# A change to a kernel

A Trainium2 kernel in Tile. Each change is traced through the code before it is run; then its result is given, and at the end why.

## The inputs

From the reference program:

~~~python
D_MODEL = 2048
BATCH = 1
SEQ = 256
DEPTH = 1
GRID_W = 64
CTX_LEN = 256
N_MOD = 6
SSD_HEAD_DIM = 64
SSD_HEADS = 32
SSD_WIDTH = SSD_HEADS * SSD_HEAD_DIM
SSD_GROUPS = 4
SSD_HPG = SSD_HEADS // SSD_GROUPS
SSD_STATE = 128
SSD_BC = SSD_GROUPS * SSD_STATE
SSD_CHUNK = 128
CONV_W = 4
CONV_PAD_LEFT = 2
LRU_WIDTH = D_MODEL
LRU_HEADS = 16
LRU_HEAD_DIM = LRU_WIDTH // LRU_HEADS
LRU_C = 8.0
FFN_HIDDEN = ((8 * D_MODEL + 2) // 3 + 255) // 256 * 256
IN_SIZES = (SSD_WIDTH, SSD_WIDTH, SSD_BC, SSD_BC, 2 * SSD_HEADS, LRU_WIDTH, LRU_WIDTH)
IN_COLS = sum(IN_SIZES)
IN_SPLITS = tuple(int(s) for s in np.cumsum(IN_SIZES)[:-1])
EPS = 1e-6
kernel_name = "hybrid_ssd_rglru_prefix_dit_block"
_first_inputs = setup_inputs
_narrow_inputs = setup_inputs
~~~

The reference program's inputs, by name, type and shape:

~~~text
x: float32 [1, 256, 2048]
c: float32 [1, 2048]
ctx: float32 [1, 256, 2048]
c_ctx: float32 [2048]
w_ada: float32 [1, 2048, 12288]
b_ada: float32 [1, 12288]
norm_mix: float32 [1, 2048]
norm_ffn: float32 [1, 2048]
w_in: float32 [1, 2048, 9280]
ssd_conv_w: float32 [1, 4, 3072]
ssd_conv_b: float32 [1, 3072]
ssd_dt_bias: float32 [1, 2, 32]
ssd_a_log: float32 [1, 2, 32]
ssd_d: float32 [1, 32]
ssd_norm: float32 [1, 2048]
w_out_ssd: float32 [1, 2048, 2048]
lru_conv_w: float32 [1, 4, 2048]
lru_conv_b: float32 [1, 2048]
lru_w_a: float32 [1, 2, 16, 128, 128]
lru_b_a: float32 [1, 2, 2048]
lru_w_x: float32 [1, 2, 16, 128, 128]
lru_b_x: float32 [1, 2, 2048]
lru_lambda: float32 [1, 2, 2048]
w_out_lru: float32 [1, 2048, 2048]
w_gate: float32 [1, 2048, 4096]
b_gate: float32 [1, 4096]
w_o: float32 [1, 2048, 2048]
ffn_w13: float32 [1, 2048, 11264]
ffn_w2: float32 [1, 5632, 2048]
final_norm: float32 [2048]
~~~

## The kernel

This version passes the check below. Parts that the changes do not touch are left out, as marked.

~~~python
# ... lines 1 to 3 stand in the diff
from concourse import mybir
from concourse._compat import with_exitstack
F32 = mybir.dt.float32
F32R = mybir.dt.float32r
AF = mybir.ActivationFunctionType
ALU = mybir.AluOpType
PSUM = bass.MemoryType.PSUM
P = 128
D = 2048
KT = D // P
T = 256
NH = 32
NG = 4
GRID_W = 64
ROWS = T // GRID_W
FH = 5632
FT = FH // P
# ... lines 21 to 26 stand in the diff
    ("lba", 32), ("lbx", 32), ("lam", 32), ("bgate", 32), ("c", 16), ("cc", 16),
]
COL = {}
_n = 0
for _k, _w in _COLS:
    COL[_k] = _n
# ... lines 33 to 46 stand in the diff
    cp = ctx.enter_context(tc.tile_pool(name="cp", bufs=1))
    wp = ctx.enter_context(tc.tile_pool(name="wp", bufs=4))
    tp = ctx.enter_context(tc.tile_pool(name="tp", bufs=2))
    big = ctx.enter_context(tc.tile_pool(name="big", bufs=1))
    pp = ctx.enter_context(tc.tile_pool(name="pp", bufs=2, space=PSUM))
    V = cp.tile([P, NCOL], F32, name="V")
    nc.sync.dma_start(V, vec)
    K = cp.tile([P, 3 * P + 2], F32, name="K")
    nc.sync.dma_start(K, cst)
    ident, mU, mL, sel = K[:, 0:P], K[:, P:2 * P], K[:, 2 * P:3 * P], K[:, 3 * P:3 * P + 2]
    DV = cp.tile([64, 2], F32, name="DV")
# ... lines 58 to 63 stand in the diff
    def col(name, i=0, n=1):
        o = COL[name] + i
        return V[:, o:o + n]
    T1 = big.tile([P, KT, 2 * T], F32R, name="T1")
    T2 = big.tile([P, KT, 2 * T], F32R, name="T2")
    yD = tc.dram_tile([KT, P, T], F32, name="yD")
# ... lines 70 to 75 stand in the diff
        return ps_tile("mm", name, 3)
    def lru_ps(name):
        return ps_tile("lru", name, 2)
    def ssd_ps(name):
        return ps_tile("ssd", name, 3)
# ... lines 81 to 87 stand in the diff
        dve.tensor_tensor(b, a, a, ALU.mult)
        dve.tensor_scalar(c, b, 1.0 / 17, None, ALU.mult)
        for k in (15, 13, 11, 9, 7, 5, 3):
            dve.scalar_tensor_tensor(c, c, 1.0 / k, b, ALU.add, ALU.mult)
        dve.scalar_tensor_tensor(a, c, 1.0, a, ALU.add, ALU.mult)
        dve.tensor_scalar(b, x, 0.0, None, ALU.max)
        dve.scalar_tensor_tensor(dst, a, 2.0, b, ALU.mult, ALU.add)
    def prep(job):
        job.w = []
        for k0 in range(0, job.kts, KP):
            n = min(KP, job.kts - k0)
            raw = wp.tile([P, KP, P], F32, tag="raw", name="raw", bufs=4)
            nc.sync.dma_start(raw[:, :n, :job.m], job.src[:, k0:k0 + n, :])
            if job.m < P:
                dve.memset(raw[:, :n, job.m:], 0.0)
            h = wp.tile([P, KP, P], F32R, tag="wh", name="wh", bufs=4)
            l = wp.tile([P, KP, P], F32R, tag="wl", name="wl", bufs=4)
# ... lines 105 to 110 stand in the diff
        for k in range(job.kts):
            h, l = job.w[k // KP]
            wh, wl = h[:, k % KP, :], l[:, k % KP, :]
            s, e = k == 0, k == last
            if job.mode == "both":
                pe.matmul(ps, wh, T1[:, k, :], start=s, stop=False)
                pe.matmul(ps, wh, T2[:, k, :], start=False, stop=False)
                pe.matmul(ps, wl, T1[:, k, :], start=False, stop=e)
            elif job.mode == "lat":
                pe.matmul(ps[:, :T], wh, T1[:, k, :T], start=s, stop=False)
                pe.matmul(ps[:, :T], wh, T2[:, k, :T], start=False, stop=False)
                pe.matmul(ps[:, :T], wl, T1[:, k, :T], start=False, stop=e)
            else:
                a = job.act(k)
                pe.matmul(ps, wh, a, start=s, stop=False, skip_group_check=True)
# ... lines 126 to 139 stand in the diff
        dve.tensor_tensor(t, ps[:, :T], t, ALU.add)
        return t
    def split(dst, src):
        act.copy(dst[:, :T], src)
# ... lines 144 to 206 stand in the diff
            act.copy(pad[:, 1, 2:2 + T], ps[:, T:])
        else:
            act.copy(pad[:, :nseq, 2:2 + T], ps[:, :nseq * T].rearrange("p (s t) -> p s t", s=nseq))
# ... lines 210 to 218 stand in the diff
    def gate_job(n):
# ... lines 220 to 281 stand in the diff
        wt = sd["wt"] = dk.tile([P, 7, 64], F32, name="wt")
        dec = sd["dec"] = dk.tile([P, 64], F32, name="dec")
        with tc.tile_pool(name="dp", bufs=1) as dp:
            x, t0, t1, t2, dt = (dp.tile([64, 2 * T], F32, name=f"dt{i}") for i in range(5))
# ... lines 286 to 292 stand in the diff
            on = ones[:64]
            o2 = t0
            dve.memset(o2, 1.0)
            ac = dp.tile([64, T], F32, name="ac")
            ex = dp.tile([64, P + T], F32, name="ex")
            f, b = slice(0, 32), slice(32, 64)
            def scan(o, i, n, pr):
                dve.tensor_tensor_scan(o, o2[pr, :n], i, 0.0, ALU.mult, ALU.add)
# ... lines 301 to 304 left out
            dve.memset(ex, 0.0)
            scan(ex[f, 0:P - 1][:, ::-1], da[f, 1:P][:, ::-1], P - 1, f)
            scan(ex[b, 1:P], da[b, P:2 * P - 1], P - 1, b)
            scan(ex[f, P:P + T - 1][:, ::-1], da[f, T + 1:2 * T][:, ::-1], T - 1, f)
            scan(ex[b, P + 1:P + T], da[b, T:2 * T - 1], T - 1, b)
# ... lines 310 to 316 stand in the diff
            pt = ssd_ps("pt")
            for i, src in enumerate((dt[:, 0:P], dt[:, P:T], ac[:, 0:P], ac[:, P:T],
                                     ex[:, 0:P], ex[:, P:2 * P], ex[:, 2 * P:])):
                pe.transpose(pt[:, 64 * i:64 * i + 64], src, ident[:64, :64])
            act.copy(wt.rearrange("p a b -> p (a b)"), pt[:, :7 * 64])
            dg = dp.tile([64, 64], F32, name="dg")
            dve.tensor_scalar(dg[f], ident[f, :64], ac[f, P - 1:P], None, ALU.mult)
# ... lines 324 to 335 stand in the diff
        def f(ps):
            gp = sd["gp"]
            Cm = sd["C"] = gp.tile([P, T], F32, tag="C", name="Cm", bufs=2)
            conv(ps, Cm.unsqueeze(1), col("cw", 4 * (20 + g), 4), col("cb", 20 + g), 1)
            sd["XS"] = gp.tile([P, 4, 2 * T], F32, tag="XS", name="XS", bufs=2)
        return f
    def xs_evac(g, t):
        def f(ps):
# ... lines 344 to 429 stand in the diff
                    for e in range(2):
# ... lines 431 to 485 stand in the diff
            act.activation(acc, t, AF.Square)
        else:
            act.activation(q, t, AF.Square)
            dve.tensor_tensor(acc, acc, q, ALU.add)
    def total_rstd(acc, name):
# ... lines 491 to 549 stand in the diff
            t = halves(ps, "wo")
# ... lines 551 to 574 stand in the diff
    def ffn_jobs(n):
# ... lines 576 to 606 stand in the diff
        return np.asarray(inputs[n])
    def ktiles(w):
        k, n = w.shape
        return w.reshape(k // P, P, n // P, P).transpose(2, 1, 0, 3)
    def chan(v, *lead):
        v = np.asarray(v)
        return v.reshape(-1, P).T
    w_in = a("w_in")[0]
    z, xs, bc, dt, xr, yr = np.split(w_in, [2048, 4096, 5120, 5184, 7232], axis=1)
    w_ada = a("w_ada")[0]
    sh, sc = w_ada[:, :D], w_ada[:, D:2 * D]
    def ada(w):
# ... lines 619 to 634 left out
    x = a("x")[0].T.reshape(KT, P, T)
    cx = a("ctx")[0].T.reshape(KT, P, T)
    wa, wx = a("lru_w_a")[0], a("lru_w_x")[0]
    return [
        np.concatenate([x, cx], axis=2).transpose(1, 0, 2),
# ... lines 640 to 646 stand in the diff
        ktiles(a("ffn_w13")[0]), ktiles(a("ffn_w2")[0]),
    ]
def kernel(**inputs):
    import numpy as _np
    import concourse.bacc as _bacc
    import concourse.tile as _tile
    from concourse import mybir as _mybir
# ... lines 654 to 656 left out
    for i, a in enumerate(_layout(inputs)):
        a = _np.ascontiguousarray(a)
        arrays[f"in_{i}_dram"] = a
        args.append(nc.dram_tensor(f"in_{i}_dram", a.shape, _mybir.dt.from_np(a.dtype), kind="ExternalInput").ap())
    args.append(nc.dram_tensor("out_0_dram", (P, KT, T), F32, kind="ExternalOutput").ap())
# ... lines 662 to 666 left out
~~~

## The check

Each version is built for the chip and then run in the instruction-level simulator with its race detector on. The run must end, and the outputs must be finite and agree with the reference within bounds. A version can fail by a data race, a semaphore race, a deadlock, NaN or inf, wrong values, a read of memory that it has not written, or a refusal by the build. The simulator fills memory that was never written with NaN and refuses most reads of bytes that still belong to an earlier tile. Tile gives a tile its slot at its first write; tiles of one tag take their slots in the order in which the code first writes them, while other ready work may be reordered; a deadlock over slots is found when the kernel is built.

## Change 1, to the kernel above

~~~diff
--- before.py
+++ after.py
@@ -1,3 +1,4 @@
+from collections import deque
 from contextlib import ExitStack
 import concourse.bass as bass
 import concourse.tile as tile
@@ -21,6 +22,7 @@
 EPS = 1e-6
 LRU_C = 8.0
 KP = 8
+N0 = 7
 _COLS = [
     ("nmix", 16), ("nffn", 16), ("fnorm", 16), ("ssdn", 16), ("bada", 96),
     ("cw", 96), ("cb", 24), ("dsk", 16), ("lcw", 64), ("lcb", 16),
@@ -33,14 +35,15 @@
     _n += _w
 NCOL = _n
 class Job:
-    def __init__(self, src, kts, mode, act, evac, m=P):
+    def __init__(self, src, kts, mode, act, evac, m=P, pre=None):
         self.src, self.kts, self.mode, self.act, self.evac, self.m = src, kts, mode, act, evac, m
+        self.pre = pre
         self.w = None
 @with_exitstack
 def hybrid_block(
     ctx: ExitStack, tc: tile.TileContext,
     xT, crow, vec, dtv, cst, w_ada_m, w_ada_r,
-    w_xr, w_xs, w_bc, w_dt, w_yr, w_z, w_gate, lru_w, w_os, w_ol, w_o, w13, w2, out,
+    w_x0, w_xr, w_xs, w_bc, w_dt, w_yr, w_z, w_gate, lru_w, w_os, w_ol, w_o, w13, w2, out,
 ):
     nc = tc.nc
     act, dve, pe = nc.scalar, nc.vector, nc.tensor
@@ -58,6 +61,7 @@
     nc.sync.dma_start(DV, dtv)
     ones = cp.tile([P, P], F32, name="ones")
     dve.memset(ones, 1.0)
+    junk = cp.tile([P, 1], F32, name="junk")
     epsb = cp.tile([P, 2], F32, name="epsb")
     dve.memset(epsb[:, 0:1], EPS)
     dve.memset(epsb[:, 1:2], 1e-30)
@@ -70,6 +74,13 @@
     rD = tc.dram_tile([KT, P, T], F32, name="rD")
     gD = tc.dram_tile([2 * KT, P, T], F32, name="gD")
     acD = tc.dram_tile([2, 2, NH, P], F32, name="acD")
+    prev = [None]
+    def fn(dst, src, func, **kw):
+        i = act.activation(dst, src, func, **kw).ins
+        if prev[0] is not None:
+            tc.add_manual_dep(i, prev[0].name, mybir.DependencyInfo(
+                mybir.DependencyClass.NoSync, mybir.DependencyReason.DATA), reason="table order")
+        prev[0] = i
     def ps_tile(tag, name, bufs):
         return pp.tile([P, 2 * T], F32, tag=tag, name=name, bufs=bufs)
     def mm_ps(name):
@@ -81,7 +92,7 @@
     def log1p_exp(dst, x, tmp):
         a, b, c = tmp
         dve.scalar_tensor_tensor(a, x, -1.0, x, ALU.mult, ALU.min)
-        act.activation(a, a, AF.Exp)
+        fn(a, a, AF.Exp)
         dve.tensor_scalar(b, a, 2.0, None, ALU.add)
         dve.reciprocal(c, b)
         dve.tensor_tensor(a, a, c, ALU.mult)
@@ -105,6 +116,8 @@
             act.copy(h[:, :n], raw[:, :n])
             dve.tensor_sub(l[:, :n], raw[:, :n], h[:, :n].bitcast(F32))
             job.w.append((h, l))
+        if job.pre:
+            job.pre()
     def product(job):
         ps = mm_ps("ps")
         last = job.kts - 1
@@ -126,14 +139,25 @@
                 pe.matmul(ps[:, T:], wl, a[:, :T], start=False, stop=e, skip_group_check=True)
         job.w = None
         job.evac(ps)
-    def run(jobs, ahead=2):
-        for j in jobs[:ahead]:
-            if j.w is None:
-                prep(j)
+    bg = deque()
+    def run(jobs, ahead=2, after=(), ada=(), every=1):
+        line = list(jobs) + list(after)
+        ada = deque(ada)
         for i, j in enumerate(jobs):
-            if i + ahead < len(jobs) and jobs[i + ahead].w is None:
-                prep(jobs[i + ahead])
+            for a in line[i:i + ahead + 1]:
+                if a.w is None:
+                    prep(a)
             product(j)
+            if i % every == every - 1 and ada:
+                ada_rest(ada.popleft())
+            for _ in range(2 if len(bg) > 7 else 1):
+                if bg:
+                    bg.popleft()()
+        for n in ada:
+            ada_rest(n)
+    def flush():
+        while bg:
+            bg.popleft()()
     def halves(ps, name):
         t = tp.tile([P, T], F32, tag="hv", name=name, bufs=4)
         act.copy(t, ps[:, T:])
@@ -144,63 +168,96 @@
         dve.tensor_sub(dst[:, T:], src, dst[:, :T].bitcast(F32))
     def rstd_of(ps, n, name):
         r = tp.tile([P, n], F32, tag="rstd", name=name, bufs=1)
-        act.activation(r, ps[:, :n], AF.Sqrt, bias=epsb[:, 0:1], scale=1.0 / D)
+        fn(r, ps[:, :n], AF.Sqrt, bias=epsb[:, 0:1], scale=1.0 / D)
         dve.reciprocal(r, r)
         return r
     MA = cp.tile([P, 4, KT], F32, name="MA")
-    SL = cp.tile([P, 32], F32, name="SL")
+    SL = cp.tile([P, 3, 32], F32, name="SL")
     with tc.tile_pool(name="st", bufs=1) as sp:
         X = sp.tile([P, KT, 2 * T], F32, name="X")
         for q in range(4):
             nc.sync.dma_start(X[:, 4 * q:4 * q + 4, :], xT[:, 4 * q:4 * q + 4, :])
         C = sp.tile([P, KT, 32], F32, name="C")
         dve.memset(C, 0.0)
-        act.activation(C[:, :, 0], col("c", 0, KT), AF.Silu)
-        act.activation(C[:, :, 1], col("cc", 0, KT), AF.Silu)
+        fn(C[:, :, 0], col("c", 0, KT), AF.Silu)
+        fn(C[:, :, 1], col("cc", 0, KT), AF.Silu)
         lt = [sp.tile([P, 32], F32, name=f"lt{i}") for i in range(4)]
         dve.tensor_scalar(lt[3], col("lam", 0, 32), -1.0, None, ALU.mult)
-        log1p_exp(SL, lt[3], lt[:3])
-        dve.tensor_scalar(SL, SL, -LRU_C, None, ALU.mult)
-        ssq = lru_ps("ssq")
-        for k in range(KT):
+        log1p_exp(lt[3], lt[3], lt[:3])
+        for i, m in enumerate((-LRU_C, -2 * LRU_C, LRU_C)):
+            dve.tensor_scalar(SL[:, i, :], lt[3], m, None, ALU.mult)
+        acc = sp.tile([P, 2 * T], F32, name="acc")
+        act.activation(acc, X[:, 0, :], AF.Square)
+        for k in range(1, KT):
             sq = sp.tile([P, 2 * T], F32, tag="sq", name="sq", bufs=2)
             act.activation(sq, X[:, k, :], AF.Square)
-            pe.matmul(ssq, ones, sq, start=k == 0, stop=k == KT - 1)
+            dve.tensor_tensor(acc, acc, sq, ALU.add)
+        ssq = lru_ps("ssq")
+        pe.matmul(ssq, ones, acc, start=True, stop=True)
         r1 = rstd_of(ssq, 2 * T, "r1")
-        for k in range(KT):
-            dve.tensor_tensor(X[:, k, :], X[:, k, :], r1, ALU.mult)
-        for j in range(KT):
-            pa = ssd_ps("pa")
+        ras = {}
+        def ada_mix(j):
+            pa = lru_ps("pa")
             for q in range(4):
-                w = sp.tile([P, 4, 2 * P], F32, tag="wa", name="wa", bufs=5)
+                w = sp.tile([P, 4, 2 * P], F32, tag="wa", name="wa", bufs=7)
                 nc.sync.dma_start(w, w_ada_m[j, :, 4 * q:4 * q + 4, :])
                 for g in range(4):
                     pe.matmul(pa[32 * g:32 * g + 32, :2 * P], C[:, 4 * q + g, :], w[:, g, :],
                               start=q == 0, stop=q == 3, tile_position=(0, 32 * g))
-            ra = sp.tile([P, 2 * P], F32, tag="ra", name="ra", bufs=2)
+            ra = ras[j] = sp.tile([P, 2 * P], F32, tag="ra", name="ra", bufs=3)
             act.copy(ra, pa[:, :2 * P])
+        def modulated(j):
+            dve.tensor_tensor(X[:, j, :], X[:, j, :], r1, ALU.mult)
+            ra = ras.pop(j)
             pb = lru_ps("pb")
-            pe.matmul(pb[:, 0:2], ra[:, :P], sel, start=True, stop=True)
-            pe.matmul(pb[:, 2:4], ra[:, P:], sel, start=True, stop=True)
-            dve.tensor_scalar(MA[:, 2:4, j], pb[:, 2:4], col("bada", j), None, ALU.add)
-            dve.tensor_scalar(MA[:, 0:2, j], pb[:, 0:2], col("bada", KT + j), 1.0, ALU.add, ALU.add)
-            dve.tensor_scalar(MA[:, 0:2, j], MA[:, 0:2, j], col("nmix", j), None, ALU.mult)
-            tt = sp.tile([P, 2 * T], F32, tag="tt", name="tt", bufs=2)
+            pe.transpose(pb[:, :P], ra[:, :P], ident)
+            pe.transpose(pb[:, P:2 * P], ra[:, P:], ident)
+            m = sp.tile([P, 2, 2], F32, tag="m", name="m", bufs=2)
+            dve.tensor_reduce(m, pb[:, :2 * P].rearrange("p (s g w) -> p s w g", s=2, g=4)[:, :, 0:2, :],
+                              mybir.AxisListType.X, ALU.add)
+            dve.tensor_scalar(MA[:, 2:4, j], m[:, 1, :], col("bada", j), None, ALU.add)
+            dve.tensor_scalar(m[:, 0, :], m[:, 0, :], col("bada", KT + j), 1.0, ALU.add, ALU.add)
+            dve.tensor_scalar(MA[:, 0:2, j], m[:, 0, :], col("nmix", j), None, ALU.mult)
+            tt = sp.tile([P, 2 * T], F32, tag="sq", name="tt", bufs=2)
             for s in range(2):
                 sl = slice(s * T, s * T + T)
                 sc, sh = MA[:, s, j:j + 1], MA[:, 2 + s, j:j + 1]
                 act.activation(T1[:, j, sl], X[:, j, sl], AF.Identity, bias=sh, scale=sc)
                 dve.tensor_scalar(tt[:, sl], X[:, j, sl], sc, sh, ALU.mult, ALU.add)
             dve.tensor_sub(T2[:, j, :], tt, T1[:, j, :].bitcast(F32))
+        ps0 = [mm_ps("ps0") for _ in range(3)] + [lru_ps("ps0")] + [ssd_ps("ps0") for _ in range(3)]
+        def slice_prep(k):
+            raw = wp.tile([P, KP, P], F32, tag="raw", name="raw0", bufs=4)
+            nc.sync.dma_start(raw[:, :N0], w_x0[k])
+            h = wp.tile([P, KP, P], F32R, tag="wh", name="wh0", bufs=4)
+            l = wp.tile([P, KP, P], F32R, tag="wl", name="wl0", bufs=4)
+            act.copy(h[:, :N0], raw[:, :N0])
+            dve.tensor_sub(l[:, :N0], raw[:, :N0], h[:, :N0].bitcast(F32))
+            return h, l
+        ada_mix(0)
+        ada_mix(1)
+        modulated(0)
+        for k in range(KT):
+            h, l = slice_prep(k)
+            if k + 2 < KT:
+                ada_mix(k + 2)
+            if k + 1 < KT:
+                modulated(k + 1)
+            for n in range(N0):
+                pe.matmul(ps0[n], h[:, n, :], T1[:, k, :], start=k == 0, stop=False)
+                pe.matmul(ps0[n], h[:, n, :], T2[:, k, :], start=False, stop=False)
+                pe.matmul(ps0[n], l[:, n, :], T1[:, k, :], start=False, stop=k == KT - 1)
     ap_stack = ExitStack()
     ap = ap_stack.enter_context(tc.tile_pool(name="ap", bufs=1))
-    pads = [ap.tile([P, 2, T + 4], F32, name=f"pad{i}") for i in range(2)]
-    for p_ in pads:
-        dve.memset(p_, 0.0)
-    npad = [0]
+    sq1 = ap.tile([P, T], F32, name="sq1")
+    pads = []
+    def new_pads(pool, n):
+        pads[:] = [pool.tile([P, 2, T + 4], F32, name=f"pad{i}") for i in range(n)]
+        for p_ in pads:
+            dve.memset(p_, 0.0)
     def conv(ps, dst, w, b, nseq, colmajor=False):
-        pad = pads[npad[0] % 2]
-        npad[0] += 1
+        pad = pads[0]
+        pads.append(pads.pop(0))
         if colmajor:
             act.copy(pad[:, 0, 2:2 + T].rearrange("p (c r) -> p r c", r=ROWS),
                      ps[:, :T].rearrange("p (r c) -> p r c", r=ROWS))
@@ -210,9 +267,25 @@
         dve.tensor_scalar(dst, pad[:, :nseq, 0:T], w[:, 0:1], b, ALU.mult, ALU.add)
         for k in range(1, 4):
             dve.scalar_tensor_tensor(dst, pad[:, :nseq, k:k + T], w[:, k:k + 1], dst, ALU.mult, ALU.add)
+    MR = cp.tile([P, 64], F32, name="MR")
+    MP = cp.tile([P, 64, 2], F32, name="MP")
+    sc = cp.tile([P, D], F32, name="sc")
+    nc.sync.dma_start(sc, crow.partition_broadcast(P))
+    fn(sc, sc, AF.Silu)
+    def ada_rest(n):
+        for h in range(2):
+            raw = wp.tile([P, KP, P], F32, tag="raw", name="rawa", bufs=4)
+            rv = raw.rearrange("p a b -> p (a b)")
+            nc.sync.dma_start(rv, w_ada_r[n, :, h * 1024:h * 1024 + 1024])
+            dve.scalar_tensor_tensor(rv, rv, 1.0, sc[:, h * 1024:h * 1024 + 1024], ALU.mult, ALU.mult,
+                                     accum_out=MP[:, n, h:h + 1])
+        if n % 16 == 15:
+            s = slice(n - 15, n + 1)
+            dve.tensor_tensor(MR[:, s], MP[:, s, 0], MP[:, s, 1], ALU.add)
+            dve.tensor_tensor(MR[:, s], MR[:, s], col("bada", 32 + n - 15, 16), ALU.add)
     def gate_evac(n):
         def f(ps):
-            t = ap.tile([P, T], F32, tag="gt", name="gt", bufs=3)
+            t = ap.tile([P, T], F32, tag="ld", name="gt", bufs=4)
             act.copy(t, ps[:, :T])
             nc.gpsimd.dma_start(gD[n], t)
         return f
@@ -220,62 +293,76 @@
         return Job(w_gate[n], KT, "lat", None, gate_evac(n))
     lru_stack = ExitStack()
     lp = lru_stack.enter_context(tc.tile_pool(name="lp", bufs=1))
+    new_pads(lp, 3)
     xcs = {}
     def lru_batch(tiles):
-        n = len(tiles)
-        R = lp.tile([P, 2, 2, 2 * T], F32, tag="R", name="R")
-        I = lp.tile([P, 2, 2, 2 * T], F32, tag="I", name="I")
-        A = lp.tile([P, 2, 2, 2 * T], F32, tag="A", name="A")
-        E = lp.tile([P, 2, 2, 2 * T], F32, tag="E", name="E")
-        for a, t in enumerate(tiles):
-            w = lp.tile([P, 4, P], F32, tag="lw", name="lw", bufs=2)
-            nc.gpsimd.dma_start(w, lru_w[t])
-            for d in range(2):
-                for g, (dst, bn) in enumerate(((R, "lba"), (I, "lbx"))):
-                    ps = lru_ps("lg")
-                    pe.matmul(ps, w[:, 2 * d + g, :], xcs[t], start=True, stop=True)
-                    act.activation(dst[:, a, d, :], ps, AF.Sigmoid, bias=col(bn, 16 * d + t))
-        ls = cp.tile([P, 2, 2, 2], F32, tag="ls", name="ls", bufs=2)
-        for a, t in enumerate(tiles):
-            for d in range(2):
-                s = SL[:, 16 * d + t:16 * d + t + 1]
-                dve.tensor_scalar(ls[:, a, d, 0:1], s, 2.0, None, ALU.mult)
-                dve.tensor_scalar(ls[:, a, d, 1:2], s, -1.0, None, ALU.mult)
-                act.activation(A[:, a, d, :], R[:, a, d, :], AF.Exp, scale=s)
-                act.activation(E[:, a, d, :], R[:, a, d, :], AF.Exp, scale=ls[:, a, d, 0:1])
-                act.activation(R[:, a, d, :], R[:, a, d, :], AF.Tanh, scale=ls[:, a, d, 1:2])
-        dve.scalar_tensor_tensor(E, E, 1.0, R, ALU.add, ALU.mult)
-        act.activation(E, E, AF.Sqrt, bias=epsb[:, 1:2])
-        for a, t in enumerate(tiles):
-            dve.tensor_tensor(I[:, a], I[:, a], xcs[t].unsqueeze(1).broadcast_to([P, 2, 2 * T]), ALU.mult)
-        dve.tensor_tensor(I, I, E, ALU.mult)
-        for a, t in enumerate(tiles):
-            lat, con = slice(0, T), slice(T, 2 * T)
-            dve.tensor_tensor_scan(R[:, a, 0, con], A[:, a, 0, con], I[:, a, 0, con], 0.0, ALU.mult, ALU.add)
-            dve.tensor_tensor_scan(R[:, a, 0, lat], A[:, a, 0, lat], I[:, a, 0, lat],
-                                   R[:, a, 0, 2 * T - 1:2 * T], ALU.mult, ALU.add)
-            dve.tensor_tensor_scan(R[:, a, 1, ::-1], A[:, a, 1, ::-1], I[:, a, 1, ::-1], 0.0, ALU.mult, ALU.add)
-            ro = lp.tile([P, T], F32, tag="ro", name="ro", bufs=2)
-            dve.tensor_tensor(ro.rearrange("p (r c) -> p c r", r=ROWS),
-                              R[:, a, 0, lat].rearrange("p (c r) -> p c r", r=ROWS),
-                              R[:, a, 1, lat].rearrange("p (c r) -> p c r", r=ROWS), ALU.add)
-            nc.gpsimd.dma_start(rD[t], ro)
-            del xcs[t]
+        st = {}
+        def gates(a):
+            def f():
+                if a == 0:
+                    st["R"] = lp.tile([P, 2, 2, 2 * T], F32, tag="R", name="R")
+                    st["I"] = lp.tile([P, 2, 2, 2 * T], F32, tag="I", name="I")
+                t = tiles[a]
+                w = lp.tile([P, 4, P], F32, tag="lw", name="lw", bufs=2)
+                nc.gpsimd.dma_start(w, lru_w[t])
+                for d in range(2):
+                    for g, (dst, bn) in enumerate((("R", "lba"), ("I", "lbx"))):
+                        ps = lru_ps("lg")
+                        pe.matmul(ps, w[:, 2 * d + g, :], xcs[t], start=True, stop=True)
+                        fn(st[dst][:, a, d, :], ps, AF.Sigmoid, bias=col(bn, 16 * d + t))
+            return f
+        def decays():
+            R = st["R"]
+            A = st["A"] = lp.tile([P, 2, 2, 2 * T], F32, tag="A", name="A")
+            E = st["E"] = lp.tile([P, 2, 2, 2 * T], F32, tag="E", name="E")
+            for a, t in enumerate(tiles):
+                for d in range(2):
+                    n = 16 * d + t
+                    fn(A[:, a, d, :], R[:, a, d, :], AF.Exp, scale=SL[:, 0, n:n + 1])
+                    fn(E[:, a, d, :], R[:, a, d, :], AF.Exp, scale=SL[:, 1, n:n + 1])
+                    fn(R[:, a, d, :], R[:, a, d, :], AF.Tanh, scale=SL[:, 2, n:n + 1])
+            dve.scalar_tensor_tensor(E, E, 1.0, R, ALU.add, ALU.mult)
+            I = st["I"]
+            for a, t in enumerate(tiles):
+                dve.tensor_tensor(I[:, a], I[:, a], xcs[t].unsqueeze(1).broadcast_to([P, 2, 2 * T]), ALU.mult)
+        def scans():
+            R, I, A, E = (st[k] for k in "RIAE")
+            fn(E, E, AF.Sqrt, bias=epsb[:, 1:2])
+            dve.tensor_tensor(I, I, E, ALU.mult)
+            for a, t in enumerate(tiles):
+                lat, con = slice(0, T), slice(T, 2 * T)
+                dve.tensor_tensor_scan(R[:, a, 0, con], A[:, a, 0, con], I[:, a, 0, con], 0.0, ALU.mult, ALU.add)
+                dve.tensor_tensor_scan(R[:, a, 0, lat], A[:, a, 0, lat], I[:, a, 0, lat],
+                                       R[:, a, 0, 2 * T - 1:2 * T], ALU.mult, ALU.add)
+                dve.tensor_tensor_scan(R[:, a, 1, ::-1], A[:, a, 1, ::-1], I[:, a, 1, ::-1], 0.0, ALU.mult, ALU.add)
+                ro = lp.tile([P, T], F32, tag="ro", name="ro", bufs=2)
+                dve.tensor_tensor(ro.rearrange("p (r c) -> p c r", r=ROWS),
+                                  R[:, a, 0, lat].rearrange("p (c r) -> p c r", r=ROWS),
+                                  R[:, a, 1, lat].rearrange("p (c r) -> p c r", r=ROWS), ALU.add)
+                nc.gpsimd.dma_start(rD[t], ro)
+                del xcs[t]
+        return [gates(0), gates(1), decays, scans]
     def xr_evac(t):
         def f(ps):
-            xc = lp.tile([P, 2 * T], F32, tag="xc", name="xc", bufs=4)
+            xc = lp.tile([P, 2 * T], F32, tag="xc", name="xc", bufs=7)
             conv(ps, xc.rearrange("p (s t) -> p s t", s=2), col("lcw", 4 * t, 4), col("lcb", t), 2, colmajor=True)
             xcs[t] = xc
             if t % 2:
-                lru_batch([t - 1, t])
+                bg.extend(lru_batch([t - 1, t]))
         return f
+    for t in range(N0):
+        xr_evac(t)(ps0[t])
+    ng = iter(range(2 * KT))
+    def gates_next(n):
+        return [gate_job(next(ng)) for _ in range(n)]
     jobs = []
-    for t in range(KT):
-        jobs.append(Job(w_xr[t], KT, "both", None, xr_evac(t)))
-        if t % 2:
-            jobs.append(gate_job(t // 2))
+    for t in range(N0, KT):
+        jobs += gates_next(2)
+        jobs.append(Job(w_xr[t - N0], KT, "both", None, xr_evac(t)))
+    jobs += gates_next(4)
     sd = {}
     def dt_evac(ps):
+        flush()
         lru_stack.close()
         sd["stack"] = ExitStack()
         dk = sd["stack"].enter_context(tc.tile_pool(name="dk", bufs=1))
@@ -286,7 +373,7 @@
             act.activation(x, ps[:64, :], AF.Identity, bias=DV[:, 0:1])
             log1p_exp(dt, x, (t0, t1, t2))
             na = dp.tile([64, 1], F32, name="na")
-            act.activation(na, DV[:, 1:2], AF.Exp)
+            fn(na, DV[:, 1:2], AF.Exp)
             dve.tensor_scalar(na, na, -1.0, None, ALU.mult)
             da = x
             dve.tensor_scalar(da, dt, na, None, ALU.mult)
@@ -310,7 +397,7 @@
             for c in range(2):
                 for d, pr in enumerate((f, b)):
                     nc.gpsimd.dma_start(acD[c, d], ac[pr, c * P:c * P + P])
-            act.activation(ex, ex, AF.Exp)
+            fn(ex, ex, AF.Exp)
             dve.tensor_tensor(ex[f, 0:P], ex[f, 0:P], dt[f, 0:P], ALU.mult)
             dve.tensor_tensor(ex[b, 0:P], ex[b, 0:P], dt[b, P:2 * P], ALU.mult)
             dve.tensor_tensor(ex[:, P:], ex[:, P:], dt[:, T:], ALU.mult)
@@ -324,12 +411,13 @@
             dve.tensor_scalar(dg[b], ident[b, :64], ac[b, P:P + 1], None, ALU.mult)
             pd = ssd_ps("pd")
             pe.matmul(pd[:, :64], on, dg, start=True, stop=True)
-            act.activation(dec, pd[:, :64], AF.Exp)
+            fn(dec, pd[:, :64], AF.Exp)
         sd["gp"] = sd["stack"].enter_context(tc.tile_pool(name="gp", bufs=1))
+        new_pads(sd["gp"], 2)
     def bs_evac(g):
         def f(ps):
             gp = sd["gp"]
-            B = sd["B"] = gp.tile([P, 2 * T], F32, tag="B", name="B", bufs=2)
+            B = sd["B"] = gp.tile([P, 2 * T], F32, tag="B", name="B", bufs=1)
             conv(ps, B.rearrange("p (s t) -> p s t", s=2), col("cw", 4 * (16 + g), 4), col("cb", 16 + g), 2)
         return f
     def cs_evac(g):
@@ -344,86 +432,96 @@
             i = 4 * g + t
             conv(ps, sd["XS"][:, t, :].rearrange("p (s t) -> p s t", s=2), col("cw", 4 * i, 4), col("cb", i), 2)
             if t == 3:
-                ssd_group(g)
+                bg.extend(ssd_group(g))
         return f
     def ssd_group(g):
         gp, wt, dec = sd["gp"], sd["wt"], sd["dec"]
         B, Cm, XS = sd["B"], sd["C"], sd["XS"]
-        for t in (B, Cm, XS):
-            act.activation(t, t, AF.Silu)
-        pb = ssd_ps("pB")
-        for q in range(4):
-            pe.transpose(pb[:, q * P:q * P + P], B[:, q * P:q * P + P], ident)
-        Bt = gp.tile([P, 4, P], F32, tag="Bt", name="Bt")
-        act.copy(Bt.rearrange("p a b -> p (a b)"), pb)
-        pc = ssd_ps("pC")
-        for c in range(2):
-            s = slice(c * P, c * P + P)
-            pe.matmul(pc[:, s], B[:, s], Cm[:, s], start=True, stop=True)
-        U = gp.tile([P, 2, P], F32, tag="U", name="U")
-        L = gp.tile([P, 2, P], F32, tag="L", name="L")
-        pcv = pc[:, :T].rearrange("p (c i) -> p c i", c=2)
-        dve.tensor_tensor(U, pcv, mU.unsqueeze(1).broadcast_to([P, 2, P]), ALU.mult)
-        dve.tensor_tensor(L, pcv, mL.unsqueeze(1).broadcast_to([P, 2, P]), ALU.mult)
         hs = (slice(8 * g, 8 * g + 8), slice(32 + 8 * g, 32 + 8 * g + 8))
-        def weighted(ps, blk, d, name):
-            o = gp.tile([P, 8, 64], F32, tag="xw", name=name, bufs=4)
-            dve.tensor_tensor(o, ps.rearrange("p (h c) -> p h c", h=8),
-                              wt[:, blk, hs[d]].unsqueeze(2).broadcast_to([P, 8, 64]), ALU.mult)
-            return o.rearrange("p h c -> p (h c)")
-        xt, xl, xc = [], [], [[], []]
-        for q in range(4):
-            px = ssd_ps("px")
-            for t in range(4):
-                pe.transpose(px[:, t * P:t * P + P], XS[:, t, q * P:q * P + P], ident)
-            if q < 2:
-                o = gp.tile([P, 4 * P], F32, tag="xt", name="xt", bufs=2)
-                act.copy(o, px)
-                xt.append(o)
-                xl.append(weighted(px, 4, q, "xl"))
-            else:
-                for d in range(2):
-                    xc[d].append(weighted(px, 3 + q, d, "xc"))
-        S = [[None, None], [None, None]]
-        for d in range(2):
-            p0 = ssd_ps("p0")
-            pe.matmul(p0, Bt[:, 2, :], xc[d][0], start=True, stop=False)
-            pe.matmul(p0, Bt[:, 3, :], xc[d][1], start=False, stop=True)
-            s0 = gp.tile([P, 4 * P], F32, tag="s0", name="s0", bufs=2)
-            act.copy(s0, p0)
-            p1 = ssd_ps("p1")
-            pe.matmul(p1, Bt[:, d, :], xl[d], start=True, stop=True)
-            s1 = gp.tile([P, 4 * P], F32, tag="s1", name="s1", bufs=2)
-            dve.tensor_tensor(s1.rearrange("p (h c) -> p h c", h=8), s0.rearrange("p (h c) -> p h c", h=8),
-                              dec[:, hs[d]].unsqueeze(2).broadcast_to([P, 8, 64]), ALU.mult)
-            dve.tensor_tensor(s1, p1, s1, ALU.add)
-            S[d][d], S[1 - d][d] = s0, s1
-        for u in range(2):
-            ys = []
-            for t in range(2):
-                ys.append(gp.tile([P, T], F32, tag="yt", name="yt", bufs=3))
+        st = {}
+        def heads(t):
+            return t.rearrange("p (h c) -> p h c", h=8)
+        def head_scale(t, d):
+            return t[:, hs[d]].unsqueeze(2).broadcast_to([P, 8, 64])
+        def products():
+            for t in (B, Cm, XS):
+                fn(t, t, AF.Silu)
+            pb = ssd_ps("pB")
+            for q in range(4):
+                pe.transpose(pb[:, q * P:q * P + P], B[:, q * P:q * P + P], ident)
+            Bt = st["Bt"] = gp.tile([P, 4, P], F32, tag="Bt", name="Bt")
+            act.copy(Bt.rearrange("p a b -> p (a b)"), pb)
+            pc = ssd_ps("pC")
             for c in range(2):
+                s = slice(c * P, c * P + P)
+                pe.matmul(pc[:, s], B[:, s], Cm[:, s], start=True, stop=True)
+            U = st["U"] = gp.tile([P, 2, P], F32, tag="U", name="U")
+            L = st["L"] = gp.tile([P, 2, P], F32, tag="L", name="L")
+            pcv = pc[:, :T].rearrange("p (c i) -> p c i", c=2)
+            dve.tensor_tensor(U, pcv, mU.unsqueeze(1).broadcast_to([P, 2, P]), ALU.mult)
+            dve.tensor_tensor(L, pcv, mL.unsqueeze(1).broadcast_to([P, 2, P]), ALU.mult)
+        def tokens(qs):
+            def weighted(ps, blk, d):
+                o = gp.tile([P, 4 * P], F32, tag="xw", name="xw", bufs=3)
+                dve.tensor_tensor(heads(o), heads(ps), head_scale(wt[:, blk], d), ALU.mult)
+                return o
+            def f():
+                for q in qs:
+                    px = ssd_ps("px")
+                    for t in range(4):
+                        pe.transpose(px[:, t * P:t * P + P], XS[:, t, q * P:q * P + P], ident)
+                    if q < 2:
+                        o = st["xt", q] = gp.tile([P, 4 * P], F32, tag="xt", name="xt", bufs=2)
+                        act.copy(o, px)
+                        st["xl", q] = weighted(px, 4, q)
+                    else:
+                        for d in range(2):
+                            st["xc", d, q - 2] = weighted(px, 3 + q, d)
+            return f
+        def context_states():
+            for d in range(2):
+                p0 = ssd_ps("p0")
+                pe.matmul(p0, st["Bt"][:, 2, :], st["xc", d, 0], start=True, stop=False)
+                pe.matmul(p0, st["Bt"][:, 3, :], st["xc", d, 1], start=False, stop=True)
+                s0 = gp.tile([P, 4 * P], F32, tag="s0", name="s0", bufs=2)
+                act.copy(s0, p0)
+                st["S", d, d] = s0
+        def carried_states():
+            for d in range(2):
+                p1 = ssd_ps("p1")
+                pe.matmul(p1, st["Bt"][:, d, :], st["xl", d], start=True, stop=True)
+                s1 = gp.tile([P, 4 * P], F32, tag="s1", name="s1", bufs=2)
+                dve.tensor_tensor(heads(s1), heads(st["S", d, d]), head_scale(dec, d), ALU.mult)
+                dve.tensor_tensor(s1, p1, s1, ALU.add)
+                st["S", 1 - d, d] = s1
+        def unit(u, c):
+            def f():
+                if c == 0:
+                    for t in range(2):
+                        st["y", t] = gp.tile([P, T], F32, tag="yt", name="yt", bufs=2)
+                U, L = st["U"], st["L"]
+                h0 = 8 * g + 4 * u
                 cs = slice(c * P, c * P + P)
                 AC = gp.tile([P, 2, 4, P], F32, tag="AC", name="AC", bufs=2)
-                h0 = 8 * g + 4 * u
                 nc.gpsimd.dma_start(AC.rearrange("p d h i -> p d (h i)"),
                                     acD[c, :, h0:h0 + 4, :].rearrange("d h i -> d (h i)").partition_broadcast(P))
                 CE = gp.tile([P, 2, 4, P], F32, tag="CE", name="CE", bufs=1)
-                act.activation(CE, AC, AF.Exp)
+                fn(CE, AC, AF.Exp)
                 CEv = CE.rearrange("p d h i -> p (d h) i")
                 dve.tensor_tensor(CEv, CEv, Cm[:, cs].unsqueeze(1).broadcast_to([P, 8, P]), ALU.mult)
-                E = gp.tile([P, 4, P], F32, tag="E", name="E", bufs=2)
+                E = gp.tile([P, 4, P], F32, tag="E", name="E", bufs=1)
                 G = gp.tile([P, 4, P], F32, tag="G", name="G", bufs=1)
                 for h in range(4):
-                    hh = 8 * g + 4 * u + h
-                    hb = 32 + hh
-                    dve.tensor_scalar(E[:, h], AC[:, 0, h], wt[:, 2 + c, hh:hh + 1], None, ALU.subtract)
+                    hf, hb = h0 + h, 32 + h0 + h
+                    dve.tensor_scalar(E[:, h], AC[:, 0, h], wt[:, 2 + c, hf:hf + 1], None, ALU.subtract)
                     dve.scalar_tensor_tensor(E[:, h], AC[:, 1, h], wt[:, 2 + c, hb:hb + 1], E[:, h],
                                              ALU.subtract, ALU.min)
-                    dve.tensor_scalar(G[:, h], U[:, c], wt[:, c, hh:hh + 1], None, ALU.mult)
+                fn(E, E, AF.Exp)
+                for h in range(4):
+                    hf, hb = h0 + h, 32 + h0 + h
+                    dve.tensor_scalar(G[:, h], U[:, c], wt[:, c, hf:hf + 1], None, ALU.mult)
                     dve.scalar_tensor_tensor(G[:, h], L[:, c], wt[:, c, hb:hb + 1], G[:, h],
                                              ALU.mult, ALU.add)
-                act.activation(E, E, AF.Exp)
                 dve.tensor_tensor(G, G, E, ALU.mult)
                 for t in range(2):
                     py = ssd_ps("py")
@@ -431,55 +529,25 @@
                         h = 2 * t + e
                         xs = slice((4 * u + h) * 64, (4 * u + h) * 64 + 64)
                         o = py[64 * e:64 * e + 64, :P]
-                        pe.matmul(o, xt[c][:, xs], G[:, h], start=True, stop=False)
-                        pe.matmul(o, S[c][0][:, xs], CE[:, 0, h], start=False, stop=False)
-                        pe.matmul(o, S[c][1][:, xs], CE[:, 1, h], start=False, stop=True)
+                        pe.matmul(o, st["xt", c][:, xs], G[:, h], start=True, stop=False)
+                        pe.matmul(o, st["S", c, 0][:, xs], CE[:, 0, h], start=False, stop=False)
+                        pe.matmul(o, st["S", c, 1][:, xs], CE[:, 1, h], start=False, stop=True)
                     i = 4 * g + 2 * u + t
-                    dve.scalar_tensor_tensor(ys[t][:, cs], XS[:, 2 * u + t, cs], col("dsk", i), py[:, :P],
+                    dve.scalar_tensor_tensor(st["y", t][:, cs], XS[:, 2 * u + t, cs], col("dsk", i), py[:, :P],
                                              ALU.mult, ALU.add)
-            for t in range(2):
-                nc.gpsimd.dma_start(yD[4 * g + 2 * u + t], ys[t])
+                    if c:
+                        nc.gpsimd.dma_start(yD[i], st["y", t])
+            return f
+        return ([products, tokens((2, 3)), context_states, tokens((0, 1)), carried_states]
+                + [unit(u, c) for u in range(2) for c in range(2)])
     jobs.append(Job(w_dt, KT, "both", None, dt_evac, m=64))
-    ng = 8
+    jobs += gates_next(4)
     for g in range(NG):
         jobs.append(Job(w_bc[g], KT, "both", None, bs_evac(g)))
         jobs.append(Job(w_bc[4 + g], KT, "lat", None, cs_evac(g)))
         for t in range(4):
             jobs.append(Job(w_xs[4 * g + t], KT, "both", None, xs_evac(g, t)))
-            if g and t != 1:
-                jobs.append(gate_job(ng))
-                ng += 1
-    while ng < 32:
-        jobs.append(gate_job(ng))
-        ng += 1
-    run(jobs)
-    for k in range(KT):
-        dve.tensor_copy(T1[:, k, T:], T2[:, k, :T].bitcast(F32))
-    sd["stack"].close()
-    ap_stack.close()
-    qp = ctx.enter_context(tc.tile_pool(name="qp", bufs=1))
-    T3 = qp.tile([P, KT, 2 * T], F32R, name="T3")
-    sq1 = qp.tile([P, T], F32, name="sq1")
-    X2 = qp.tile([P, KT, T], F32, name="X2")
-    nc.sync.dma_start(X2, xT[:, :, :T])
-    sc = qp.tile([P, D], F32, name="sc")
-    nc.sync.dma_start(sc, crow.partition_broadcast(P))
-    act.activation(sc, sc, AF.Silu)
-    ld_stack = ExitStack()
-    ldp = ld_stack.enter_context(tc.tile_pool(name="ldp", bufs=4))
-    MR = cp.tile([P, 64], F32, name="MR")
-    MP = cp.tile([P, 64, 2], F32, name="MP")
-    def ada_rest(n):
-        for h in range(2):
-            raw = wp.tile([P, KP, P], F32, tag="raw", name="rawa", bufs=4)
-            rv = raw.rearrange("p a b -> p (a b)")
-            nc.sync.dma_start(rv, w_ada_r[n, :, h * 1024:h * 1024 + 1024])
-            dve.scalar_tensor_tensor(rv, rv, 1.0, sc[:, h * 1024:h * 1024 + 1024], ALU.mult, ALU.mult,
-                                     accum_out=MP[:, n, h:h + 1])
-        if n % 16 == 15:
-            s = slice(n - 15, n + 1)
-            dve.tensor_tensor(MR[:, s], MP[:, s, 0], MP[:, s, 1], ALU.add)
-            dve.tensor_tensor(MR[:, s], MR[:, s], col("bada", 32 + n - 15, 16), ALU.add)
+    jobs += gates_next(2 * KT - sum(j.mode == "lat" for j in jobs) + NG)
     def square_sum(t, acc, first):
         q = tp.tile([P, T], F32, tag="sqt", name="sqt", bufs=2)
         if first:
@@ -491,59 +559,64 @@
         ps = lru_ps(name)
         pe.matmul(ps[:, :T], ones, acc, start=True, stop=True)
         return rstd_of(ps, T, name + "r")
-    def z_evac(i):
-        y = ldp.tile([P, T], F32, tag="ld", name="yl", bufs=4)
-        nc.gpsimd.dma_start(y, yD[i])
+    def loads(*srcs):
+        ts = []
+        def f():
+            for src in srcs:
+                t = ap.tile([P, T], F32, tag="ld", name="ldt", bufs=4)
+                nc.gpsimd.dma_start(t, src)
+                ts.append(t)
+        return ts, f
+    def z_job(i):
+        ys, pre = loads(yD[i])
         def f(ps):
             t = halves(ps, "zt")
-            act.activation(t, t, AF.Silu)
-            dve.tensor_tensor(t, t, y, ALU.mult)
+            fn(t, t, AF.Silu)
+            dve.tensor_tensor(t, t, ys[0], ALU.mult)
             square_sum(t, sq1, i == 0)
             g = col("ssdn", i)
             act.activation(T2[:, i, :T], t, AF.Copy, scale=g)
             dve.scalar_tensor_tensor(T2[:, i, T:], t, g, T2[:, i, :T].bitcast(F32), ALU.mult, ALU.subtract)
-        return f
-    def yr_evac(i):
-        r = ldp.tile([P, T], F32, tag="ld", name="rl", bufs=4)
-        nc.gpsimd.dma_start(r, rD[i])
+        return Job(w_z[i], KT, "packed", h_act, f, pre=pre)
+    def yr_job(i):
+        rs, pre = loads(rD[i])
         def f(ps):
             t = halves(ps, "yt")
-            act.activation(t, t, AF.Gelu_apprx_tanh)
-            dve.tensor_tensor(t, t, r, ALU.mult)
+            fn(t, t, AF.Gelu_apprx_tanh)
+            dve.tensor_tensor(t, t, rs[0], ALU.mult)
             split(T3[:, i, :], t)
-        return f
+        return Job(w_yr[i], KT, "packed", h_act, f, pre=pre)
     def h_act(k):
         return T1[:, k, :]
-    jobs = []
-    for i in range(KT):
-        jobs.append(Job(w_yr[i], KT, "packed", h_act, yr_evac(i)))
-    for i in range(KT):
-        def f(ps, i=i, g=z_evac(i)):
-            g(ps)
-            ada_rest(i)
-        jobs.append(Job(w_z[i], KT, "packed", h_act, f))
-    run(jobs)
+    z_jobs = [z_job(i) for i in range(KT)]
+    yr_jobs = [yr_job(i) for i in range(KT)]
+    run(jobs, after=z_jobs, ada=range(32), every=2)
+    for k in range(KT):
+        dve.tensor_copy(T1[:, k, T:], T2[:, k, :T].bitcast(F32))
+    run(z_jobs, after=yr_jobs)
     rs1 = total_rstd(sq1, "rs1")
+    flush()
+    sd["stack"].close()
+    qp = ctx.enter_context(tc.tile_pool(name="qp", bufs=1, side="right"))
+    T3 = qp.tile([P, KT, 2 * T], F32R, name="T3")
+    X2 = qp.tile([P, KT, T], F32, name="X2")
+    nc.sync.dma_start(X2, xT[:, :, :T])
     def mix_jobs(n):
-        gs = ldp.tile([P, T], F32, tag="ld", name="gsl", bufs=4)
-        gr = ldp.tile([P, T], F32, tag="ld", name="grl", bufs=4)
-        nc.gpsimd.dma_start(gs, gD[n])
-        nc.gpsimd.dma_start(gr, gD[KT + n])
+        gg, pre = loads(gD[n], gD[KT + n])
         st = {}
         def fs(ps):
-            act.activation(gs, gs, AF.Sigmoid, bias=col("bgate", n))
-            act.activation(gr, gr, AF.Sigmoid, bias=col("bgate", KT + n))
+            gs, gr = gg
+            fn(gs, gs, AF.Sigmoid, bias=col("bgate", n))
+            fn(gr, gr, AF.Sigmoid, bias=col("bgate", KT + n))
             st["o"] = t = halves(ps, "os")
             dve.tensor_tensor(t, t, rs1, ALU.mult)
             dve.tensor_tensor(t, t, gs, ALU.mult)
         def fr(ps):
             t, o = halves(ps, "or"), st["o"]
-            dve.tensor_tensor(t, t, gr, ALU.mult)
+            dve.tensor_tensor(t, t, gg[1], ALU.mult)
             dve.tensor_tensor(t, t, o, ALU.add)
             split(T1[:, n, :], t)
-            ada_rest(16 + 2 * n)
-            ada_rest(17 + 2 * n)
-        return [Job(w_os[n], KT, "packed", lambda k: T2[:, k, :], fs),
+        return [Job(w_os[n], KT, "packed", lambda k: T2[:, k, :], fs, pre=pre),
                 Job(w_ol[n], KT, "packed", lambda k: T3[:, k, :], fr)]
     def wo_evac(i):
         def f(ps):
@@ -551,24 +624,12 @@
             dve.scalar_tensor_tensor(X2[:, i, :], t, MR[:, i:i + 1], X2[:, i, :], ALU.mult, ALU.add)
             square_sum(X2[:, i, :], sq1, i == 0)
         return f
-    jobs = []
+    mixj = []
     for n in range(KT):
-        jobs += mix_jobs(n)
+        mixj += mix_jobs(n)
     for i in range(KT):
-        jobs.append(Job(w_o[i], KT, "packed", h_act, wo_evac(i)))
-    run(jobs)
-    rs2 = total_rstd(sq1, "rs2")
-    sg = cp.tile([P, KT], F32, name="sg")
-    dve.tensor_scalar(sg, MR[:, 32:48], 1.0, None, ALU.add)
-    dve.tensor_tensor(sg, sg, col("nffn", 0, KT), ALU.mult)
-    for k in range(KT):
-        t = tp.tile([P, T], F32, tag="hv", name="h2", bufs=4)
-        dve.tensor_tensor(t, X2[:, k, :], rs2, ALU.mult)
-        dve.tensor_scalar(t, t, sg[:, k:k + 1], MR[:, 16 + k:17 + k], ALU.mult, ALU.add)
-        split(T1[:, k, :], t)
-    ld_stack.close()
-    fp = ctx.enter_context(tc.tile_pool(name="fp", bufs=1))
-    T4 = fp.tile([P, FT - 2 * KT, 2 * T], F32R, name="T4")
+        mixj.append(Job(w_o[i], KT, "packed", h_act, wo_evac(i)))
+    run(yr_jobs, after=mixj, ada=range(32, 40), every=2)
     def f_act(k):
         t = (T2, T3, T4)[k // KT]
         return t[:, k % KT, :]
@@ -576,31 +637,48 @@
         st = {}
         def fg(ps):
             st["g"] = t = halves(ps, "fg")
-            act.activation(t, t, AF.Silu)
+            fn(t, t, AF.Silu)
         def fu(ps):
             t = halves(ps, "fu")
             dve.tensor_tensor(t, t, st["g"], ALU.mult)
             split(f_act(n), t)
-            if n < 16:
-                ada_rest(48 + n)
         return [Job(w13[n], KT, "packed", h_act, fg), Job(w13[FT + n], KT, "packed", h_act, fu)]
     def w2_evac(i):
         def f(ps):
             t = halves(ps, "w2")
             dve.scalar_tensor_tensor(X2[:, i, :], t, MR[:, 48 + i:49 + i], X2[:, i, :], ALU.mult, ALU.add)
-            square_sum(X2[:, i, :], sq1, i == 0)
+            square_sum(X2[:, i, :], sq2, i == 0)
+            act.activation(X2[:, i, :], X2[:, i, :], AF.Copy, scale=col("fnorm", i))
         return f
-    jobs = []
+    ffnj = []
     for n in range(FT):
-        jobs += ffn_jobs(n)
+        ffnj += ffn_jobs(n)
     for i in range(KT):
-        jobs.append(Job(w2[i], FT, "packed", f_act, w2_evac(i)))
-    run(jobs)
-    rs3 = total_rstd(sq1, "rs3")
+        ffnj.append(Job(w2[i], FT, "packed", f_act, w2_evac(i)))
+    run(mixj[:2 * KT], after=mixj[2 * KT:], ada=range(40, 44), every=8)
+    fn(junk, epsb[:, 0:1], AF.Sqrt)
+    run(mixj[2 * KT:], after=ffnj, ada=range(44, 48), every=3)
+    sg = cp.tile([P, KT], F32, name="sg")
+    dve.tensor_scalar(sg, MR[:, 32:48], 1.0, None, ALU.add)
+    dve.tensor_tensor(sg, sg, col("nffn", 0, KT), ALU.mult)
+    rs2 = total_rstd(sq1, "rs2")
     for k in range(KT):
-        dve.scalar_tensor_tensor(X2[:, k, :], X2[:, k, :], col("fnorm", k), rs3, ALU.mult, ALU.mult)
-        if k % 4 == 3:
-            nc.sync.dma_start(out[:, k - 3:k + 1, :], X2[:, k - 3:k + 1, :])
+        t = tp.tile([P, T], F32, tag="hv", name="h2", bufs=4)
+        dve.scalar_tensor_tensor(t, X2[:, k, :], sg[:, k:k + 1], rs2, ALU.mult, ALU.mult)
+        sh = MR[:, 16 + k:17 + k]
+        act.activation(T1[:, k, :T], t, AF.Identity, bias=sh)
+        dve.scalar_tensor_tensor(T1[:, k, T:], t, sh, T1[:, k, :T].bitcast(F32), ALU.add, ALU.subtract)
+    ap_stack.close()
+    fp = ctx.enter_context(tc.tile_pool(name="fp", bufs=1))
+    T4 = fp.tile([P, FT - 2 * KT, 2 * T], F32R, name="T4")
+    sq2 = fp.tile([P, T], F32, name="sq2")
+    run(ffnj[:2 * FT], after=ffnj[2 * FT:], ada=range(48, 64), every=5)
+    fn(junk, epsb[:, 0:1], AF.Sqrt)
+    run(ffnj[2 * FT:])
+    rs3 = total_rstd(sq2, "rs3")
+    for k in range(0, KT, 4):
+        dve.tensor_tensor(X2[:, k:k + 4, :], X2[:, k:k + 4, :], rs3.unsqueeze(1).broadcast_to([P, 4, T]), ALU.mult)
+        (nc.sync, nc.gpsimd)[k // 4 % 2].dma_start(out[:, k:k + 4, :], X2[:, k:k + 4, :])
 def _layout(inputs):
     import numpy as np
     def a(n):
@@ -640,7 +718,7 @@
         a("c")[0], vec, dtv, cst,
         np.concatenate([ada(sc), ada(sh)], axis=3),
         w_ada[:, 2 * D:].T.reshape(64, P, D),
-        ktiles(xr), ktiles(xs), ktiles(bc), dt.reshape(KT, P, 64).transpose(1, 0, 2),
+        xr[:, :N0 * P].reshape(KT, P, N0, P), ktiles(xr[:, N0 * P:]), ktiles(xs), ktiles(bc), dt.reshape(KT, P, 64).transpose(1, 0, 2),
         ktiles(yr), ktiles(z), ktiles(a("w_gate")[0]),
         np.stack([wa[0], wx[0], wa[1], wx[1]], axis=2).transpose(0, 1, 2, 3),
         ktiles(a("w_out_ssd")[0]), ktiles(a("w_out_lru")[0]), ktiles(a("w_o")[0]),
~~~

### Trace

1. The hunks in order:
- Import of deque; `N0 = 7`; `Job` gains `pre`; new input `w_x0`; a `junk` column.
- `fn` chains table activations with NoSync edges.
- `run` gains `after`, `ada`, `every` and a background deque `bg`.
- `SL` becomes [P,3,32]. The square sum goes through `acc`.
- `ada_mix`/`modulated` use tag lru. Seven `ps0` accumulators cover mm 3, lru 1, ssd 3.
- Conv pads move to lp and gp. `sc`, `MR`, `MP` move earlier.
- LRU and SSD work become closures; B, xw, yt and E lose a buffer.
- z jobs now precede yr jobs, with loads on tag "ld".
- qp opens with `side="right"`; `sq2` is new. The FFN input, the final scaling and `_layout` change.

2. PSUM. Banks are 3 + 2 + 3 = 8. In lru the first writes are ssq, pa0, pa1, pb0, then at k=0 pa2, pb1, `ps0[3]`. From then on one slot is held and pa/pb alternate in the other; pa is freed by `act.copy(ra, ...)`, pb by `tensor_reduce`. At k=15 only the `ps0` matmuls remain. Each `ps0` has a bank to itself, so its `start=k == 0` clears no other group's bits.

3. Modulation values. `ra` has row 32g+w. Transposing it gives column 32g+w, and the view (s g w) has w=32; slicing 0:2 and reducing over g gives `m[P, s, w]`. Part s=0 is the scale, s=1 the shift, matching `concatenate([ada(sc), ada(sh)])`. The four `pa` matmuls write all 128 rows, so no unwritten row is transposed. The `bada` columns match the old ones.

4. First xr tiles. `w_x0[k]` is [P,7,P], and `raw[:, :N0]` takes it. `h[:, n, :]` is K-tile k of column block n. The other blocks come from `ktiles(xr[:, 896:])`, nine of them, indexed t-7 = 0..8. Values agree.

5. LRU queue. Tiles 0..6 fill xc's seven slots, and bg holds 12 closures. Does the eighth xc starve? Gate job 0 pops 2 and job 1 pops 2, which includes `scans` of tiles 0 and 1, so two slots are free before t=7 at job 2. At t=8 ten closures are popped and 4..7 live. R, I, A, E have one buffer and batches run in sequence. `flush()` precedes `lru_stack.close()`. The factors -8, -16, +8 equal the old SL, 2·SL, -SL. In `log1p_exp(lt[3], lt[3], ...)` x is last read for b before dst is written.

6. Gate count. 9·2 + 4 + 4 = 26. Lat jobs are then 26 + 4 = 30, and the last call gives 32 - 30 + 4 = 6, total 32. The iterator ends exactly.

7. SSD queue. g0's x3 makes 9 and pops 2. Jobs bs1..x2 leave 2; x3 of g1 makes 11 and pops U10, U11 of g0. At bs2 the evacuation first writes B2, while `products` of g1, reader of B1, is traced just after. With bufs=1, is this a slot deadlock? B2's DVE write waits for the release of B1, which needs the Silu, transposes and pc of group 1. Their inputs are B1, C1, XS1, the ssd slots and the Bt/U/L tiles of g0, all with readers traced earlier. None depends on B2, and the fn chain behind them ends in g0's Exp. No cycle; ready work may pass the blocked write. B3 against `products` of g2 is the same.

8. xw with 3 buffers. `tokens((2,3))` writes xc00, xc10, xc01, then xc11 as the fourth. It waits for xc00, read by p0 of d=0, whose inputs are xc00 and xc01, both present. ssd slots: px3, p0, p0, three. The old code wrote six tiles over four buffers, its fifth waiting on a p0 matmul traced after it, and it built. This closes.

9. Other reuse. C and XS have two buffers: `U11` of g1 pops at bs3, before C3 and XS3 are written. yt has two, and U10's tiles wait for U01's DMAs. After g3's x3 bg is 10; six gates leave 2; z0 and z1 pop U10 and U11. yD[12] is loaded in z12's `pre`, traced at z10, after its write. gp closes after `flush()`.

10. Tag ld, four slots. z: at most 3 live. yr14's turn: yr14, yr15 and two for mix0 = 4. In mix, fs n holds 2 and prepares 2 more, 4; pair n-1 is already consumed. No cycle.

11. T1/T2. The copy of T2's latent low part into T1 follows all "both"/"lat" jobs; z then overwrites T2, yr reads only T1 and writes T3. mix writes T1 after yr. `T3`, `T4`, `sq2` are bound before their evacuations run.

12. ada coverage. 66 jobs at every 2 give 33 slots for 32; 16/2 = 8; 32/8 = 4; 16/3 gives 5 for 4; 88/5 gives 17 for 16. MR 0:16 is ready before w_o, 32:48 before `sg`, 48:64 before w2.

13. Space per partition. cp about 13,984; wp 49,152; tp 8,192; big 65,536: 136,864.
- st: 32,768+2,048+512+2,048+4,096+28,672+3,072+64 = 73,280, total 210,144.
- lp 59,488 + ap 5,120: 201,472.
- gp 65,600 + dk 2,048 + ap 5,120: 209,632.
- qp 49,152 + fp 25,600: 211,616.

The Trainium skill's SBUF page leaves about 208 KiB = 212,992 after descriptor scratch. The old last phase was near 211,392. All fit, the tightest by about 1,200 bytes.

14. fn edges. Each new activation names the earlier one, so edges follow trace order. Data edges run the same way, and no fn waits on a slot freed by a later fn. All sit on ScalarE, a strict FIFO by the Trainium skill's TensorE page, so NoSync suffices for order. `junk` is written and never read.

15. Final values. `X2` is squared into `sq2` before its scaling by `fnorm`, then multiplied by rs3: the same product. h2 is X2·sg·rs2 plus the shift, split into high and low. sq1 is read by rs2 before `ap_stack.close()`.

16. Forecast. No certain fault appears. The riskiest new access is B2's first write ahead of B1's reads; it closes because `products` of g1 needs nothing of B2. What remains is tight space and the unseen handling of `side="right"`. A pass is expected.

Verdict before the run: it passes the check (chance of passing: 82 in 100).

### Result

The version passed the check.

## Why change 1 passed

A near version produced NaN or inf:

~~~text
NonfiniteError: gD_88 has 32768 nan elements, 100%
~~~

From that version to this one:

~~~diff
--- before.py
+++ after.py
@@ -248,7 +248,4 @@
                 pe.matmul(ps0[n], h[:, n, :], T2[:, k, :], start=False, stop=False)
                 pe.matmul(ps0[n], l[:, n, :], T1[:, k, :], start=False, stop=k == KT - 1)
-    for k in range(KT):
-        nc.gpsimd.dma_start(yD[k], T1[:, k, :T].bitcast(F32))
-        nc.gpsimd.dma_start(rD[k], T2[:, k, :T].bitcast(F32))
     ap_stack = ExitStack()
     ap = ap_stack.enter_context(tc.tile_pool(name="ap", bufs=1))
@@ -551,5 +548,5 @@
         for t in range(4):
             jobs.append(Job(w_xs[4 * g + t], KT, "both", None, xs_evac(g, t)))
-    jobs += gates_next(4)
+    jobs += gates_next(2 * KT - sum(j.mode == "lat" for j in jobs) + NG)
     def square_sum(t, acc, first):
         q = tp.tile([P, T], F32, tag="sqt", name="sqt", bufs=2)
~~~

The easiest place to break is the count of gate jobs. The old kernel closed it with `while ng < 32:`, and the change removed that loop. Gate tiles now come from `iter(range(2 * KT))`. The calls give 9·2 = 18, then 4, then 4, which is 26. With the four `cs_evac` jobs, 30 jobs in `jobs` have mode "lat". The last call therefore asks for 32 - 30 + 4 = 6, and all 32 tiles of `gD` are written by `nc.gpsimd.dma_start(gD[n], t)`.

The near version ended with `gates_next(4)`, so only 30 gate jobs existed and `gD[30]` and `gD[31]` had no writer. `mix_jobs` reads them through `loads(gD[n], gD[KT + n])` at n = 14 and 15. The message names 32768 NaN elements, which is 128 × 256, exactly one such tile. The first one met is likely `gD[30]`; the message does not print the index.

The deciding rule is the check's own: memory never written holds NaN. The count itself comes from the code. The result also shows that the single-buffer `B` and the space both build.

On a chip. No chip run of this version is shown, and a pass in the simulator leaves that open.

The trace in hindsight. The forecast was right. Step 6 decided it: it counted 26 gate jobs, 30 of mode "lat", 6 more, 32 in all, which is the very count the near version missed. Step 16 nevertheless named B2's first write as the riskiest access rather than this one.



The recount agrees for the 12 closures after tile 6, the 66 jobs, the 10 closures after the last `xs_evac`, and the largest total of 211,616 bytes. The pass settles the open doubts at build level: `side="right"`, the about 1,200 bytes left, and the slot waits of `B` and `xw`. The handling of `side` had rested on unseen builder behaviour.

To carry over. When a fill-up loop such as `while ng < 32` is replaced by fixed-size batches of jobs, add up the batches and match them with every DRAM tile index that a later stage reads.
